# A change to a kernel

A Trainium2 kernel in raw Bass. Each change is traced through the code before it is run; then its result is given, and at the end why.

## The inputs

From the reference program:

~~~python
D_MODEL = 1024
BATCH = 1
SEQ = 256
DEPTH = 2
HEAD_DIM = 64
ROPE_DIM = HEAD_DIM // 4
ROPE_THETA = 500000.0
Q_BLOCK = 128
FOX_HEADS = D_MODEL // (2 * HEAD_DIM)
NSA_HEADS = D_MODEL // (2 * HEAD_DIM)
NSA_KV_GROUPS = 2
NSA_HPG = NSA_HEADS // NSA_KV_GROUPS
CMP_BLOCK = 32
CMP_STRIDE = 16
CMP_HIDDEN = 2 * HEAD_DIM
SLC_BLOCK = 64
SLC_TOPK = 16
WINDOW = 512
DIFF_HEADS = D_MODEL // (2 * HEAD_DIM)
MEM_TOKENS = 256
MEM_HEADS = 4
D_FF = 256 * math.ceil(8 * D_MODEL / 3 / 256)
N_EVEN = (DEPTH + 1) // 2
N_ODD = DEPTH // 2
RMS_EPS = 1e-6
FOX_W = FOX_HEADS * HEAD_DIM
NSA_W = NSA_HEADS * HEAD_DIM
NSA_KV_W = NSA_KV_GROUPS * HEAD_DIM
EVEN_SPLITS = (FOX_W, FOX_W, FOX_W, FOX_HEADS, NSA_W) + (NSA_KV_W,) * 6 + (3 * NSA_HEADS,)
EVEN_IN = sum(EVEN_SPLITS)
MIX_W = FOX_W + NSA_W
DIFF_QK_W = DIFF_HEADS * 2 * HEAD_DIM
DIFF_V_W = DIFF_HEADS * 2 * HEAD_DIM
ODD_IN = 2 * DIFF_QK_W + DIFF_V_W
MEM_W = MEM_HEADS * HEAD_DIM
GRID_W = 64
EPS = 1e-6
NA_HEADS = 8
def setup_inputs(seed=0):
    out = dict(first_inputs(seed))
    for name, value in second_inputs(seed + 1).items():
        if name != "x":
            out[name + "_2"] = value
    return out
def setup_inputs(seed=0):
    import zlib
    import numpy as np
    out = dict(_drawn_inputs(seed))
    spreads = {}
    factors = {'ev_cmp_pos_k': 8.0,
     'ev_cmp_pos_v': 3.152,
     'od_subln_g': 4.622,
     'ffn1_norm_2': 4.678,
     'na_q_norm_2': 8.0,
     'na_k_norm_2': 8.0,
     'na_rpb_2': 26.411,
     'gla_gf_bias_2': 55.808,
     'gla_gb_bias_2': 57.512,
     'gla_out_norm_2': 7.679,
     'mla_cq_norm_2': 8.0,
     'mla_ckv_norm_2': 6.295,
     'mla_q_norm_2': 8.0,
     'mla_k_norm_2': 8.0,
     'ffn2_norm_2': 4.799,
     'gla_gf_up_2': 8.0,
     'gla_gb_up_2': 8.0}
    for name, (base, spread) in spreads.items():
        noise = np.random.default_rng([zlib.crc32(name.encode()), seed]).standard_normal(out[name].shape)
        drawn = base * np.exp(spread * noise) if base else spread * noise
        out[name] = __import__('jax').numpy.asarray(drawn.astype(out[name].dtype))
    for name, factor in factors.items():
        out[name] = (out[name] * factor).astype(out[name].dtype)
    return out
~~~

## The kernel

This version passes the check below. Parts that the changes do not touch are left out, as marked.

~~~python
import itertools
import math
from collections import namedtuple
from contextlib import ExitStack
import numpy as np
import concourse.bass as bass
from concourse import mybir
F32 = mybir.dt.float32
F32R = mybir.dt.float32r
BF16 = mybir.dt.bfloat16
I32 = mybir.dt.int32
ALU = mybir.AluOpType
ACT = mybir.ActivationFunctionType
AX = mybir.AxisListType
P = 128
T = 256
TT = T // P
D = 1024
KD = D // P
# ... lines 20 to 28 left out
NC = (T - CMP_BLOCK) // CMP_STRIDE + 1
D_FF = 2816
# ... lines 31 to 43 left out
GRID_W = 64
NA_H = 8
# ... lines 46 to 68 left out
TBL_W = TBL_HI - TBL_LO
SLOT = 2048
RAW_SLOTS = 6
# ... lines 72 to 77 stand in the diff
    p = np.arange(P)
    t = np.arange(T)
    parts = {}
# ... lines 81 to 102 left out
    half = MLA_ROPE // 2
# ... lines 104 to 115 left out
        arrays.append(np.concatenate(cols, axis=1))
# ... lines 117 to 152 left out
    def up(self, k=1):
        self.n += k
        return self.sem, k
    def now(self):
        return self.sem, self.n
Marks = namedtuple("Marks", "pe act dve pool")
Norm = namedtuple("Norm", "turn split rest")
class Bank:
# ... lines 161 to 164 left out
        self.drained = start
# ... lines 166 to 169 left out
    def drained(self, mark):
# ... lines 171 to 185 left out
class Unit:
    def __init__(self, shape, parts, split=True):
        self.shape, self.parts, self.split = shape, parts, split
        self.used = self.landed = None
        self.whole = self.own = False
# ... lines 191 to 196 stand in the diff
    units = []
    nk = W.shape[0] // P
    for c, n in chunks:
# ... lines 200 to 202 left out
        for k0 in range(0, nk, kk):
# ... lines 204 to 206 left out
def memory_units(wk, wv):
    units = []
    for k0 in range(0, KD, KD // 2):
        src = [w[k0 * P:(k0 + KD // 2) * P, :].rearrange("(k p) n -> p k n", p=P) for w in (wk, wv)]
        units.append(Unit((KD // 2, 2 * MEM_H * HD), lambda v, src=src: [
            (v[:, :, 0:MEM_H * HD], src[0]), (v[:, :, MEM_H * HD:2 * MEM_H * HD], src[1])]))
# ... lines 213 to 234 stand in the diff
            later = memory_units(a["ca_wk"][1], a["ca_wv"][1])
            units += memory_units(a["ca_wk"][0], a["ca_wv"][0]) + later[0:1]
            for m in "kv":
# ... lines 238 to 241 left out
        else:
            units += gemm_units(a["od_w_in"][0], DIFF_CHUNKS)
            units += half_units(a["od_w_out"][0], 0) + half_units(a["od_w_out"][0], KD // 2)
        units += gemm_units(a["ca_wq"][l], chunked(MEM_H * HD))
# ... lines 246 to 256 stand in the diff
        units += gates[1][:half] + gemm_units(a["mla_w_uq_2"][l], MLA_CHUNKS) + gates[1][half:]
# ... lines 258 to 265 stand in the diff
        place = {"next": -(-nc.sbuf_base // 32) * 32}
        def sb(name, shape, dt=F32, over=None):
            size = -(-int(np.prod(shape[1:])) * (2 if dt is BF16 else 4) // 32) * 32
# ... lines 269 to 279 left out
        h_hi = sb("h_hi", [P, KD, T], F32R)
        h_lo = sb("h_lo", [P, KD, T], F32R)
        hT2 = sb("hT2", [P, KD, T])
        o_buf = sb("o_buf", [P, TT, D])
        early = sb("early", [P, a["early"].shape[1]], over=("o_buf", 0))
        sq = sb("sq", [P, TT, D])
        z = sb("z", [P, TT, ZC["gates"]])
        FF_N = 2 * TT * FF_CHUNK
        ff_hid = sb("ff_hid", [P, 2, TT, FF_CHUNK], over=("z", 0))
        ff_silu = sb("ff_silu", [P, 2, TT, FF_CHUNK], over=("z", FF_N))
# ... lines 290 to 292 left out
        qT = sb("qT", [P, KD, T])
        kT = sb("kT", [P, KD, T])
        cq_hi = sb("cq_hi", [P, 2, T], F32R, over=("z", 768))
        cq_lo = sb("cq_lo", [P, 2, T], F32R, over=("z", ZC["gates"] + 768))
        y_hi = sb("y_hi", [P, KD // 2, T], F32R, over=("hT2", 0))
# ... lines 298 to 303 stand in the diff
        gain = sb("gain", [P, TT, D])
        oT_hi = sb("oT_hi", [P, KD // 2, T], F32R, over=("o_buf", D))
        oT_lo = sb("oT_lo", [P, KD // 2, T], F32R)
# ... lines 307 to 314 left out
        up = sb("up", [GLA_RANK + 1, 2, T])
# ... lines 316 to 327 left out
        pe_did = signal("pe_did")
        act_did = signal("act_did")
        dve_did = signal("dve_did")
# ... lines 331 to 334 left out
        more_landed = signal("more_landed")
        late_landed = signal("late_landed")
        gain_landed = [signal(f"gain_landed{i}") for i in range(4)]
# ... lines 338 to 344 stand in the diff
            u.slot, u.before = n % HI_SLOTS, rounds[n - HI_SLOTS] if n >= HI_SLOTS else None
        banks = [Bank(ctx.enter_context(nc.psum_tensor(f"bank{i}", [P, 512], F32)), dve_did.now()) for i in range(8)]
        turn = {"evac": 0, "gain": 0, "taken": 0, "loaded": 0, "parted": 0,
                "normed": [pool_did.now()] * TT, "under way": iter(()), "gentle": False, "steps": 0, "lag": LAG}
        own_units = [u for u in units if u.own]
        block = ctx.enter_context(nc.Block())
        def C(name, shape=None, rows_=P):
# ... lines 352 to 354 left out
        ident = C("ident")
# ... lines 356 to 363 left out
        def fill(n=1):
            while n > 0 and fillers:
                if next(fillers[0], None) is None:
                    fillers.pop(0)
                    continue
                n -= 1
                turn["steps"] += 1
# ... lines 371 to 385 stand in the diff
            u.asked = turn["steps"]
        def part(i, pieces=1):
            u = split_units[i]
            n = u.shape[0] * u.shape[1]
            hi = own_hi[:, 0:n] if u.own else w_hi[:, u.slot, 0:n]
            u.hi = hi.rearrange("p (a b) -> p a b", a=u.shape[0])
            raw_, lo_ = (v.rearrange("p a b -> p (a b)") for v in (u.raw, u.lo))
            def low(cs, rounded):
# ... lines 394 to 399 stand in the diff
                u.pieces.append((cs.stop, u.parted))
            behind = None
            for p0 in range(0, n, n // pieces):
                cs = slice(p0, p0 + n // pieces)
                @block.scalar
                def _(act):
                    act.wait_ge(*u.landed)
# ... lines 407 to 411 left out
                    elif u.before is not None:
                        act.wait_ge(*u.before.used)
                    act.copy(hi[:, cs], raw_[:, cs]).then_inc(*act_did.up())
# ... lines 415 to 422 left out
                yield True
        def load_first(n):
            for _ in range(n):
# ... lines 426 to 436 stand in the diff
                return True
            if u.before.used is None:
# ... lines 439 to 445 left out
                turn["loaded"] += 1
        def prepare_steps(pieces=1):
# ... lines 448 to 454 stand in the diff
                    pass
        def trickle(n=1):
# ... lines 457 to 460 left out
        def take(ahead=True, pieces=1):
# ... lines 462 to 474 left out
        def to_T(nblk, src, dst, width=P, scale=None, group=2, dst_lo=None, ready=None, fills=0, after=None,
                 times=None):
# ... lines 477 to 481 left out
        def to_T_steps(groups, nblk, src, dst, width=P, scale=None, group=2, dst_lo=None, ready=None, after=None,
                       times=None):
            before = marks() if after is None else after
            for b0 in range(0, nblk, group):
# ... lines 486 to 525 left out
                def _(act):
# ... lines 527 to 533 left out
                    elif scale is None:
                        act.copy(dst(b0, n), ps).then_inc(*act_did.up())
# ... lines 536 to 545 left out
                def _(dve):
                    dve.wait_ge(*act_did.now())
                    if scale is None:
                        dve.tensor_tensor(dst_lo(b0, n), ps, dst(b0, n).bitcast(F32),
                                          ALU.subtract).then_inc(*dve_did.up())
                    else:
                        for b in range(n):
                            dve.scalar_tensor_tensor(dst_lo(b0 + b, 1), ps[:, b:b + 1, :], scale(b0 + b),
                                                     dst(b0 + b, 1).bitcast(F32), ALU.mult,
                                                     ALU.subtract).then_inc(*dve_did.up())
# ... lines 556 to 562 left out
        def unit_steps(h, k0, u, nk, c, n, pair, there, evac, at=None):
# ... lines 564 to 566 left out
        def tile_steps(tt, h, k0, u, nk, c, n, pair, there, evac, at=None):
# ... lines 568 to 571 left out
            for ka in range(0, kk, step):
                last = ka + step == kk
                @block.tensor
                def _(pe):
                    if there is not None and (ka == 0 or there(k0 + ka + step) is not there(k0 + ka)):
                        turned = there(k0 + ka + step)
# ... lines 578 to 601 left out
        def gemm_steps(h, nk, chunks, evac, ready, by_block=False):
            if isinstance(ready, Marks):
                ready = Ready([ready], nk)
            for c, n in chunks:
                pair = [next_bank() for _ in range(TT)]
# ... lines 607 to 634 left out
        def gemm_by_tile(h, nk, chunks, evac, ready):
            whole = []
            for at, (c, n) in enumerate(chunks):
                pair = banks[4 + 2 * at:6 + 2 * at]
# ... lines 639 to 646 left out
        def gemm(h, nk, chunks, evac, ready=None):
# ... lines 648 to 685 left out
            def _(dve):
                if squared is not None:
                    dve.wait_ge(*squared)
                dve.wait_ge(*dve_did.now())
                dve.tensor_scalar(dst, dst, scale, eps, ALU.mult, ALU.add).then_inc(*dve_did.up())
            @block.gpsimd
            def _(pool):
                pool.wait_ge(*dve_did.now())
                pool.tensor_tensor(dst, dst, C("minus_half")[:, 0:n], ALU.pow).then_inc(*pool_did.up())
# ... lines 695 to 731 left out
        def scale_heads(dst, src, r, heads):
            w = src.shape[3]
            def part(eng, tt):
                return eng.tensor_tensor(dst[:, tt], src[:, tt],
                                         r[:, tt * heads:(tt + 1) * heads].unsqueeze(2).broadcast_to([P, heads, w]),
                                         ALU.mult)
# ... lines 738 to 755 left out
        def attention(groups, pT, after=None, plan=None):
# ... lines 757 to 766 left out
            def scores(i):
# ... lines 768 to 772 left out
                def _(pe):
# ... lines 774 to 784 left out
                    for tt in range(TT):
                        pairs = [g["qk"](j, tt) for j in range(2)]
                        for m in range(len(pairs[0])):
                            for j in range(2):
                                l, r = pairs[j][m]
                                mm = pe.matmul(tile(i, j, tt), l, r, start=(m == 0 and (tt == 0 or not masked)),
# ... lines 791 to 795 left out
                    if masked:
                        for j in range(2):
                            w = g["mask"].shape[2]
                            mm = pe.matmul(diagonal(i, j) if w == P else view(i, j)[:, :, 0:w], bf_ident[:, :], g["mask"],
# ... lines 800 to 872 left out
            def normed(i):
# ... lines 874 to 876 left out
                sums, recip = js[:, 8:12], js[:, 12:16]
# ... lines 878 to 900 left out
            def turned(i):
# ... lines 902 to 904 left out
                for j in range(2):
                    bank = next_bank()
                    @block.tensor
                    def _(pe):
                        pe.wait_ge(*bank.drained)
                        pe.wait_ge(*s["normed"][j])
# ... lines 911 to 916 left out
            def copied(i):
# ... lines 918 to 920 left out
                def _(act):
                    act.wait_ge(*s["turned"][0])
                    act.copy(pT[0:kw, 0, 0:w], s["tbanks"][0].t[0:kw, 0:w]).then_inc(*act_did.up())
                s["tbanks"][0].drained = act_did.now()
                @block.vector
                def _(dve):
                    dve.wait_ge(*s["turned"][1])
                    dve.tensor_copy(pT[0:kw, 1, 0:w], s["tbanks"][1].t[0:kw, 0:w]).then_inc(*dve_did.up())
                s["tbanks"][1].drained = dve_did.now()
            def summed(i):
                g, s = groups[i], st[i]
                kw = g["kw"]
                first = g.get("first", True)
# ... lines 934 to 970 left out
                if g["by"] == "rows":
                    @block.scalar
                    def _(act):
                        act.wait_ge(*full)
                        act.copy(g["out"], bank.t[:, 0:TT * P].rearrange("p (t w) -> p t w", t=TT)).then_inc(*act_did.up())
                    bank.drained = act_did.now()
                    return
                hi, lo = g["out"]
                w = T if g["by"] == "halves" else 2 * T
                @block.scalar
                def _(act):
                    act.wait_ge(*full)
                    act.copy(hi, bank.t[:, 0:w]).then_inc(*act_did.up())
                @block.vector
                def _(dve):
                    dve.wait_ge(*act_did.now())
                    dve.tensor_tensor(lo, bank.t[:, 0:w], hi.bitcast(F32), ALU.subtract).then_inc(*dve_did.up())
# ... lines 988 to 991 left out
            def begin(i):
# ... lines 993 to 1024 left out
        def ffn(ready, r, finish, following=None):
            before = marks()
            NF = D_FF // FF_CHUNK
# ... lines 1028 to 1033 stand in the diff
                def _(pe):
                    if k0 == 0:
                        for tt in tiles:
                            pe.wait_ge(*pair[c % 2][tt].drained)
                    pe.wait_ge(*u.parted)
# ... lines 1039 to 1050 left out
            def hidden(c, tiles=range(TT)):
                full = pe_did.now()
                for tt in tiles:
                    bank = pair[c % 2][tt]
                    @block.scalar
                    def _(act):
                        act.wait_ge(*full)
                        if c >= 2:
                            act.wait_ge(*hid_done[(c - 2, tt)])
                        elif c == 0:
                            act.wait_ge(*before.dve)
                            act.wait_ge(*turn["normed"][tt])
# ... lines 1063 to 1065 left out
                    def _(dve):
                        dve.wait_ge(*act_did.now())
                        dve.wait_ge(*turn["normed"][tt])
                        if c >= 2:
                            dve.wait_ge(*turned[c - 2])
# ... lines 1071 to 1080 stand in the diff
                            m = pe.transpose(bank.t[:, (b * TT + tt) * P:(b * TT + tt + 1) * P],
                                             ff_hid[:, c % 2, tt, b * P:(b + 1) * P], ident)
                    m.then_inc(*pe_did.up())
# ... lines 1084 to 1086 left out
                def _(act):
                    act.wait_ge(*turned[c])
                    if c >= 2:
                        act.wait_ge(*down_done[c - 2])
                    act.copy(ff_hi[:, c % 2, :, :], ps).then_inc(*act_did.up())
                @block.vector
                def _(dve):
                    dve.wait_ge(*act_did.now())
                    dve.tensor_tensor(ff_lo[:, c % 2, :, :], ps, ff_hi[:, c % 2, :, :].bitcast(F32),
                                      ALU.subtract).then_inc(*dve_did.up())
                split[c] = bank.drained = dve_did.now()
            def down(c, u, blocks=range(KB)):
                @block.tensor
                def _(pe):
# ... lines 1101 to 1103 left out
                    pe.wait_ge(*split[c])
                    pe.wait_ge(*u.parted)
                    for b in blocks:
                        for tt in range(TT):
                            ts_ = slice(tt * P, (tt + 1) * P)
                            for half in range(2):
                                m = three_products(pe, acc[tt * 2 + half].t[:, :], ff_hi[:, c % 2, b, ts_],
                                                   ff_lo[:, c % 2, b, ts_], u, b, slice(half * 512, (half + 1) * 512),
                                                   c == 0 and b == 0, c == NF - 1 and b == KB - 1)
                    m.then_inc(*pe_did.up())
# ... lines 1114 to 1119 stand in the diff
                def _(pe):
                    pe.wait_ge(*split[NF - 1])
                    pe.wait_ge(*u.parted)
# ... lines 1123 to 1130 left out
            first = [take(ahead=False), take(ahead=False)]
            for tt in range(TT):
                gate_up(0, first[0], 0, [tt])
                if tt == 0:
                    ready.later(banks[4:8])
# ... lines 1136 to 1156 stand in the diff
                    for done in [last_down(u, tt, half) for half in range(2)]:
                        finish(*done)
                return None
# ... lines 1160 to 1180 left out
        def add_half(tt, c, n, bank, full):
            @block.vector
            def _(dve):
                dve.wait_ge(*full)
                dve.wait_ge(*squares_read["x"])
                xs = x[:, tt, c:c + n]
                dve.scalar_tensor_tensor(xs, bank.t[:, :], 0.5, xs, ALU.mult, ALU.add).then_inc(*dve_did.up())
# ... lines 1188 to 1190 left out
        def begin_norm(src, col, r):
# ... lines 1192 to 1208 left out
            def split_half(tt, half, full, at_):
                ts_ = slice(tt * P, (tt + 1) * P)
                for q in (2 * half, 2 * half + 1):
# ... lines 1212 to 1220 left out
                    def _(dve):
                        dve.wait_ge(*act_did.now())
                        for b in range(2):
                            dve.scalar_tensor_tensor(h_lo[:, k0 + b, ts_], bank.t[:, b * P:(b + 1) * P], gains[b],
                                                     h_hi[:, k0 + b, ts_].bitcast(F32), ALU.mult,
                                                     ALU.subtract).then_inc(*dve_did.up())
# ... lines 1227 to 1238 left out
            first = {}
            def turn_first():
                first["full"], first["at"] = turn_tile(0, banks[0:4])
# ... lines 1242 to 1271 left out
        def load_gain(src):
# ... lines 1273 to 1275 left out
            def _(sp):
                sp.wait_ge(*gain_used[g])
                sp.dma_start(gain[:, g, :], src.partition_broadcast(P)).then_inc(*gain_landed[g].up(16))
# ... lines 1279 to 1281 left out
        class Sublayer:
# ... lines 1283 to 1285 left out
            def leave(self, tt, c, n, bank, full):
# ... lines 1287 to 1304 left out
                def end():
# ... lines 1306 to 1309 left out
            def summed(self, tt):
                @block.vector
                def _(dve):
                    dve.wait_ge(*self.squared)
                    dve.scalar_tensor_tensor(stat[:, 60 + tt:61 + tt], stat[:, 56 + tt:57 + tt], EPS,
                                             stat[:, 58 + tt:59 + tt], ALU.add, ALU.add).then_inc(*dve_did.up())
                @block.gpsimd
                def _(pool):
                    pool.wait_ge(*dve_did.now())
                    pool.tensor_tensor(stat[:, 60 + tt:61 + tt], stat[:, 60 + tt:61 + tt], C("minus_half")[:, 0:1],
                                       ALU.pow).then_inc(*pool_did.up())
                self.powered[tt] = pool_did.now()
            def multiply(self, tt, c, bank, squared):
                gv, landed, _ = self.gain
# ... lines 1324 to 1344 left out
        def blocks_of(hi, lo, n, first=0):
# ... lines 1346 to 1358 left out
        def _(sp):
            sp.dma_start(x[:, 0, :], a["x"][0, 0:P, :]).then_inc(*const_landed.up(16))
        landed = const_landed.now()
        load_first(1)
        @block.sync
        def _(sp):
            sp.dma_start(x[:, 1, :], a["x"][0, P:T, :]).then_inc(*second_landed.up(16))
# ... lines 1366 to 1368 left out
        def _(sp):
            sp.dma_start(const[:, FIRST:CONST_N], a["const"][:, FIRST:CONST_N]).then_inc(*more_landed.up(16))
        load_first(2)
        @block.sync
        def _(sp):
            sp.dma_start(early[:, :], a["early"]).then_inc(*late_landed.up(16))
            for at_, m in ((0, "k"), (HD, "k"), (2 * HD, "v")):
                sp.dma_start(w2_kv[:, at_:at_ + HD], a[f"ev_cmp_w2_{m}"][0]).then_inc(*late_landed.up(16))
            sp.dma_start(gate[:, :, :], a["mem"][0].rearrange("(t p) d -> p t d", p=P)).then_inc(*late_landed.up(16))
# ... lines 1378 to 1389 left out
        def _(dve):
            dve.wait_ge(*landed)
        @block.gpsimd
        def _(pool):
            pool.memset(rs[:, :], 1.0).then_inc(*pool_did.up())
        @block.scalar
        def _(act):
            act.wait_ge(*pool_did.now())
            act.activation(small[:, 0:1], rs[:, 31:32], ACT.Copy, scale=1.0).then_inc(*act_did.up())
            act.wait_ge(*landed)
        @block.gpsimd
        def _(pool):
            pool.wait_ge(*landed)
        bank = next_bank()
        @block.tensor
        def _(pe):
            pe.wait_ge(*landed)
            for tile in range(2):
                m = pe.transpose(bank.t[:, tile * P:(tile + 1) * P], rows[:, tile, :], ident)
            m.then_inc(*pe_did.up())
        full = pe_did.now()
# ... lines 1411 to 1419 left out
        bank.drained = dve_did.now()
        @block.scalar
        def _(act):
            act.wait_ge(*bank.drained)
        def rotate(v, heads, half, cos, sin, work=sq, before=None):
            x1, x2 = v[:, :, :, 0:half], v[:, :, :, half:2 * half]
            shape = [P, TT, heads, half]
# ... lines 1427 to 1470 left out
        def _(dve):
            dve.tensor_copy(bf_ident[:, :], ident).then_inc(*dve_did.up())
# ... lines 1473 to 1483 left out
            def _(dve):
                dve.wait_ge(*more_landed.now())
                dve.tensor_copy(bf_causal[:, :], causal[:, 0:P]).then_inc(*dve_did.up())
                dve.tensor_copy(bf_short[:, 0:TT * NC], C("cmp")).then_inc(*dve_did.up())
# ... lines 1488 to 1494 left out
        hi = float(np.float32(6.28125))
# ... lines 1496 to 1552 left out
        def memory_multiply(l, k0, at):
# ... lines 1554 to 1557 left out
            def keep(tt, c, n, bank, full):
                r = rs[:, 28 + tt:29 + tt]
                @block.scalar
                def _(act):
                    act.wait_ge(*full)
                    act.wait_ge(*mem_marks["normed"])
                    act.activation(memory_kv[l][:, tt, :], bank.t[:, 0:n], ACT.Copy, scale=r).then_inc(*act_did.up())
# ... lines 1565 to 1577 left out
        def out_steps(acc, h, k0, ready, leave=None):
# ... lines 1579 to 1586 left out
        def half_of_o(k0, after, scale=None):
# ... lines 1588 to 1592 left out
        def even_mixer(post_gain):
# ... lines 1594 to 1610 left out
                def _(dve):
                    dve.wait_ge(*logged)
                    for m in range(3):
                        dve.tensor_copy(lf3[:, :, 32 * m:32 * m + FOX_H], lfs).then_inc(*dve_did.up())
# ... lines 1615 to 1696 left out
            def compress():
# ... lines 1698 to 1707 left out
                for m, name in enumerate(("kc", "vc")):
                    for g in range(2):
                        bank = next_bank()
                        @block.tensor
                        def _(pe):
# ... lines 1713 to 1719 left out
                            for tt in range(TT):
                                src = z[:, tt, EV[name] + g * HD:EV[name] + (g + 1) * HD]
                                mm = pe.matmul(bank.t[HD:P, 0:T], src, C("shift", (TT,))[:, tt, :],
# ... lines 1723 to 1725 left out
                        def _(dve):
                            dve.wait_ge(*pe_did.now())
                            dve.tensor_copy(wins[m][:, g, :], bank.t[:, 0:T]).then_inc(*dve_did.up())
# ... lines 1729 to 1732 left out
                for m in range(2):
# ... lines 1734 to 1736 left out
                    def _(pe):
# ... lines 1738 to 1741 left out
                        for l in range(NL):
                            mm = pe.matmul(bank.t[:, 0:3 * NC].rearrange("p (g c) -> p g c", g=3), cw1.raw[:, l, :],
# ... lines 1744 to 1749 left out
                    def _(dve):
                        dve.wait_ge(*before.pool)
                        dve.wait_ge(*pe_did.now())
                        dve.tensor_copy(pos_h, bank.t[:, 2 * NC:2 * NC + 1]).then_inc(*dve_did.up())
# ... lines 1754 to 1760 left out
                    def _(act):
                        act.wait_ge(*positioned)
                        act.activation(hidden, bank.t[:, 0:2 * NC], ACT.Gelu_apprx_tanh,
                                       bias=sq[:, 0, 64 + m:65 + m]).then_inc(*act_did.up())
# ... lines 1765 to 1944 left out
                def _(dve):
                    dve.wait_ge(*squared)
                    for tt in range(TT):
                        dve.tensor_reduce(r[:, tt * HH:(tt + 1) * HH], v[:, tt], AX.X, ALU.add).then_inc(*dve_did.up())
# ... lines 1949 to 1976 left out
            first_half = out_steps(acc, h_in, 0, there["half"])
# ... lines 1978 to 2028 left out
                    def _(dve):
                        dve.wait_ge(*pe_did.now())
                        dve.tensor_scalar(qT[:, 0:PAIRS, ts_], ps, HD ** -0.5, None, ALU.mult).then_inc(*dve_did.up())
# ... lines 2032 to 2034 left out
                    def _(act):
                        act.wait_ge(*pe_did.now())
                        act.activation(qT[:, 0:PAIRS, ts_], ps, ACT.Copy, scale=HD ** -0.5).then_inc(*act_did.up())
# ... lines 2038 to 2102 left out
                    def _(act):
                        act.wait_ge(*full)
                        act.copy(pT_of(tt, j), bank.t[:, :]).then_inc(*act_did.up())
# ... lines 2106 to 2108 left out
                def _(dve):
                    dve.wait_ge(*full)
                    dve.tensor_copy(pT_of(tt, j), bank.t[:, :]).then_inc(*dve_did.up())
# ... lines 2112 to 2129 left out
                def _(act):
                    act.wait_ge(*pe_did.now())
                    act.copy(h_hi[:, 0:PAIRS, ts_], ps).then_inc(*act_did.up())
                @block.vector
                def _(dve):
                    dve.wait_ge(*act_did.now())
                    dve.tensor_tensor(h_lo[:, 0:PAIRS, ts_], ps, h_hi[:, 0:PAIRS, ts_].bitcast(F32),
                                      ALU.subtract).then_inc(*dve_did.up())
# ... lines 2138 to 2253 left out
            def _(pool):
                pool.wait_ge(*got)
                for tt in range(TT):
                    pool.tensor_tensor(bias_h[s][:, tt, :], bias_h[s][:, tt, :], C("na"), ALU.add).then_inc(
                        *pool_did.up())
# ... lines 2259 to 2261 left out
            def _(act):
                act.wait_ge(*after.pe)
                act.wait_ge(*after.act)
                act.wait_ge(*after.dve)
                act.activation(dst, src, ACT.Silu).then_inc(*act_did.up())
        gate_there, gate_used, mixed, last = {}, {}, {}, {}
        def start_gates(before, chunks=chunked(D)):
# ... lines 2269 to 2292 left out
                def _(pool):
                    pool.wait_ge(*dve_did.now())
                    pool.wait_ge(*mixed[(tt, c)])
                    pool.tensor_tensor(sum_, sum_, mine, ALU.add).then_inc(*pool_did.up())
# ... lines 2297 to 2462 left out
            def _(act):
                act.wait_ge(*pe_did.now())
                act.wait_ge(*before.dve)
                act.activation(dec, bank.t[:, 0:16], ACT.Exp).then_inc(*act_did.up())
# ... lines 2467 to 2641 left out
            def _(act):
                act.wait_ge(*summed.pe)
                act.wait_ge(*summed.dve)
                for tt in range(TT):
                    act.activation(squares[:, tt], ov[:, tt], ACT.Square).then_inc(*act_did.up())
# ... lines 2647 to 2965 left out
~~~

## The check

Each version is built for the chip and then run in the instruction-level simulator with its race detector on. The run must end, and the outputs must be finite and agree with the reference within bounds. A version can fail by a data race, a semaphore race, a deadlock, NaN or inf, wrong values, a read of memory that it has not written, or a refusal by the build. The simulator fills memory that was never written with NaN and refuses most reads of bytes that still belong to an earlier tile.

## Change 1, to the kernel above

~~~diff
--- before.py
+++ after.py
@@ -72,6 +72,7 @@
 HI_SLOTS = 3
 LAG = 1
 FF_CHUNK = 256
+FAST_PAIRS = (4, 8)
 PIECES = 4
 GLA_FILLS = (4, 8, 12, 4)
 def constants():
@@ -191,6 +192,10 @@
         self.opened = self.before = None
         self.at = self.asked = 0
         self.pieces = []
+        self.slot_before = self.place = None
+        self.pieces_n = 1
+        self.last_sum = None
+        self.summed = True
     def parted_upto(self, k):
         return next(mark for end, mark in self.pieces if end >= k * self.shape[1])
 def gemm_units(W, chunks):
@@ -213,22 +218,51 @@
     return units
 def half_units(W, k0):
     return gemm_units(W[k0 * P:(k0 + KD // 2) * P, :], chunked(D))
+Seven = namedtuple("Seven", "b11 b12 b21 b22 t1 t2 t3 t4")
 def ffn_units(wg, wu, wd):
-    units = []
     chunks = wd.shape[0] // FF_CHUNK
-    for c in range(chunks + 1):
-        if c < chunks:
-            for k0 in range(0, KD, KD // 2):
-                src = [w[k0 * P:(k0 + KD // 2) * P, c * FF_CHUNK:(c + 1) * FF_CHUNK].rearrange(
-                    "(k p) n -> p k n", p=P) for w in (wg, wu)]
-                units.append(Unit((KD // 2, 2 * FF_CHUNK), lambda v, src=src: [
-                    (v[:, :, 0:FF_CHUNK], src[0]), (v[:, :, FF_CHUNK:2 * FF_CHUNK], src[1])]))
-        if c >= 1:
-            src = wd[(c - 1) * FF_CHUNK:c * FF_CHUNK, :].rearrange("(k p) n -> p k n", p=P)
-            units.append(Unit((FF_CHUNK // P, D), lambda v, src=src: [(v, src)]))
-    return units
+    def gate_up(c, k0):
+        src = [w[k0 * P:(k0 + KD // 2) * P, c * FF_CHUNK:(c + 1) * FF_CHUNK].rearrange(
+            "(k p) n -> p k n", p=P) for w in (wg, wu)]
+        return Unit((KD // 2, 2 * FF_CHUNK), lambda v: [
+            (v[:, :, 0:FF_CHUNK], src[0]), (v[:, :, FF_CHUNK:2 * FF_CHUNK], src[1])])
+    def down(c):
+        src = wd[c * FF_CHUNK:(c + 1) * FF_CHUNK, :].rearrange("(k p) n -> p k n", p=P)
+        return Unit((FF_CHUNK // P, D), lambda v: [(v, src)])
+    loads, takes, sevens, owed, c = [], [], {}, [], 0
+    while c < chunks:
+        if c in FAST_PAIRS:
+            b11, b21, b12, b22 = [gate_up(c + m, k0) for m in range(2) for k0 in (0, KD // 2)]
+            t1, t2, t3, t4 = [Unit(b11.shape, None) for _ in range(4)]
+            for u in (b11, b21, b22, t1, t2, t3, t4):
+                u.summed, u.pieces_n = False, 2
+            sevens[c] = Seven(b11, b12, b21, b22, t1, t2, t3, t4)
+            before = down(c - 1)
+            loads += [b11, b12, b22, b21, before]
+            takes += [b11, t1, t2, b21, before, t3, t4, b22]
+            owed = [c, c + 1]
+            c += 2
+            continue
+        both = [gate_up(c, 0), gate_up(c, KD // 2)]
+        both += [down(m) for m in owed]
+        loads += both
+        takes += both
+        owed = [] if c + 1 in FAST_PAIRS else [c]
+        c += 1
+    both = [down(m) for m in owed]
+    return loads + both, takes + both, sevens
 def weight_stream(a):
-    units = []
+    loads, takes, sevens, units = [], [], [], []
+    def flush():
+        loads.extend(units)
+        takes.extend(units)
+        units.clear()
+    def feed_forward(*w):
+        flush()
+        first, second, third = ffn_units(*w)
+        loads.extend(first)
+        takes.extend(second)
+        sevens.append(third)
     for l in range(DEPTH):
         if l % 2 == 0:
             units += gemm_units(a["ev_w_in"][0], FOX_CHUNKS + NSA_CHUNKS)
@@ -246,11 +280,11 @@
         units[-1].own = True
         src = a["ca_wo"][l].rearrange("(k p) n -> p k n", p=P)
         units.append(Unit((MEM_H * HD // P, D), lambda v, src=src: [(v, src)]))
-        units += ffn_units(a["ffn_wg"][l], a["ffn_wu"][l], a["ffn_wd"][l])
+        feed_forward(a["ffn_wg"][l], a["ffn_wu"][l], a["ffn_wd"][l])
     for l in range(DEPTH):
         w_in = a["w_in_2"][l]
         gates = [gemm_units(w_in, [(ZC["gates"] + i * D + c, n) for c, n in chunked(D)]) for i in range(3)]
-        units += ffn_units(a["ffn1_w1_2"][l], a["ffn1_w3_2"][l], a["ffn1_w2_2"][l])
+        feed_forward(a["ffn1_w1_2"][l], a["ffn1_w3_2"][l], a["ffn1_w2_2"][l])
         units += gemm_units(w_in, IN_CHUNKS)
         units += gates[0] + gemm_units(a["w_br_na_2"][l], chunked(D))
         half = len(gates[1]) // 2
@@ -258,8 +292,8 @@
         units += gemm_units(a["mla_w_ukv_2"][l], chunked(MLA_H * (MLA_NOPE + MLA_V)))
         units += gemm_units(a["w_br_gla_2"][l], chunked(D)) + gates[2] + gemm_units(a["w_br_mla_2"][l], chunked(D))
         units += half_units(a["w_out_2"][l], 0) + half_units(a["w_out_2"][l], KD // 2)
-        units += ffn_units(a["ffn2_w1_2"][l], a["ffn2_w3_2"][l], a["ffn2_w2_2"][l])
-    return units
+        feed_forward(a["ffn2_w1_2"][l], a["ffn2_w3_2"][l], a["ffn2_w2_2"][l])
+    return loads, takes, sevens
 def program(nc, a, const_where, col_of, out):
     ctx = ExitStack()
     with ctx:
@@ -298,6 +332,14 @@
         y_lo = sb("y_lo", [P, KD // 2, T], F32R, over=("hT2", KD // 2 * T))
         own_hi = sb("own_hi", [P, SLOT], F32R, over=("hT2", 0))
         tmp = sb("tmp", [P, TT, D])
+        hn = sb("hn", [P, KD, T], over=("tmp", 0))
+        extra = [sb(f"extra_{name}", [P, SLOT], over=(name, 0)) for name in ("hT2", "o_buf", "tmp")]
+        extra_lo = [sb(f"extra_lo_{name}", [P, SLOT], F32R, over=(name, 0)) for name in ("hT2", "o_buf", "tmp")]
+        mixed_hi = sb("mixed_hi", [P, 7, KD // 2, P], F32R, over=("qT", 0))
+        mixed_raw = sb("mixed_raw", [P, 4, KD // 2, P], over=("z", 4 * FF_N))
+        mixed_lo = sb("mixed_lo", [P, 6, KD // 2, P], F32R, over=("z", 4 * FF_N))
+        mixed_last = sb("mixed_last", [P, KD // 2, P], F32R, over=("kT", KD * T - KD // 2 * P))
+        parts_of = sb("parts_of", [P, 4, 2 * FF_CHUNK], over=("sq", 0))
         raw = sb("raw", [P, RAW_SLOTS, SLOT])
         w_lo = sb("w_lo", [P, RAW_SLOTS, SLOT], F32R, over=("raw", 0))
         w_hi = sb("w_hi", [P, HI_SLOTS, SLOT], F32R)
@@ -338,7 +380,9 @@
         slot_landed = [signal(f"slot_landed{i}") for i in range(RAW_SLOTS)]
         out_landed = signal("out_landed")
         misc_landed = signal("misc_landed")
-        units = weight_stream(a)
+        loads, units, sevens = weight_stream(a)
+        for n, u in enumerate(loads):
+            u.place, u.slot_before = n % RAW_SLOTS, loads[n - RAW_SLOTS] if n >= RAW_SLOTS else None
         split_units = [u for u in units if u.split]
         rounds = [u for u in split_units if not u.own]
         for n, u in enumerate(rounds):
@@ -371,15 +415,15 @@
                 if turn["gentle"]:
                     trickle()
         def load(i):
-            u = units[i]
+            u = loads[i]
             n = u.shape[0] * u.shape[1]
-            slot = i % RAW_SLOTS
+            slot = u.place
             u.raw = raw[:, slot, 0:n].rearrange("p (a b) -> p a b", a=u.shape[0])
             u.lo = w_lo[:, slot, 0:n].rearrange("p (a b) -> p a b", a=u.shape[0])
             @block.sync
             def _(sp):
-                if i >= RAW_SLOTS:
-                    sp.wait_ge(*units[i - RAW_SLOTS].used)
+                if u.slot_before is not None:
+                    sp.wait_ge(*u.slot_before.used)
                 for dst, src in u.parts(u.raw):
                     sp.dma_start(dst, src).then_inc(*slot_landed[slot].up(16))
             u.landed = slot_landed[slot].now()
@@ -394,6 +438,8 @@
                 @block.vector
                 def _(dve):
                     dve.wait_ge(*rounded)
+                    if u.last_sum is not None:
+                        dve.wait_ge(*u.last_sum)
                     dve.tensor_tensor(lo_[:, cs], raw_[:, cs], hi[:, cs].bitcast(F32), ALU.subtract).then_inc(
                         *dve_did.up())
                 u.parted = dve_did.now()
@@ -426,11 +472,13 @@
                 load(turn["loaded"])
                 turn["loaded"] += 1
         def slot_free(n):
-            return n < len(units) and (n < RAW_SLOTS or units[n - RAW_SLOTS].used is not None)
+            return n < len(loads) and (loads[n].slot_before is None or loads[n].slot_before.used is not None)
         def may_part(n):
             if n >= len(split_units) or split_units[n].landed is None:
                 return False
             u = split_units[n]
+            if not u.summed:
+                return False
             if u.own:
                 return u.opened is not None
             if u.before is None:
@@ -448,7 +496,7 @@
             load_more()
             while may_part(turn["parted"]):
                 turn["parted"] += 1
-                yield from part(turn["parted"] - 1, pieces)
+                yield from part(turn["parted"] - 1, max(pieces, split_units[turn["parted"] - 1].pieces_n))
         def prepare(pieces=1):
             for steps in (turn["under way"], prepare_steps(pieces)):
                 for _ in steps:
@@ -1028,6 +1076,7 @@
             KB = FF_CHUNK // P
             pair = [banks[0:2], banks[2:4]]
             acc = banks[4:8]
+            seven = sevens.pop(0)
             hid_done, turned, split, down_done = {}, {}, {}, {}
             def gate_up(c, u, k0, tiles=range(TT)):
                 @block.tensor
@@ -1071,10 +1120,12 @@
                         dve.scalar_tensor_tensor(ff_hid[:, c % 2, tt, :], bank.t[:, FF_CHUNK:2 * FF_CHUNK], r(tt),
                                                  ff_silu[:, c % 2, tt, :], ALU.mult, ALU.mult).then_inc(*dve_did.up())
                     hid_done[(c, tt)] = bank.drained = dve_did.now()
-            def transposes(c):
-                bank = pair[c % 2][0]
+            def transposes(c, named=None):
+                bank = named or pair[c % 2][0]
                 @block.tensor
                 def _(pe):
+                    if named is not None:
+                        pe.wait_ge(*bank.drained)
                     pe.wait_ge(*hid_done[(c, 1)])
                     for b in range(KB):
                         for tt in range(TT):
@@ -1114,6 +1165,179 @@
                 down_done[c] = pe_did.now()
                 if blocks[-1] == KB - 1:
                     u.used = down_done[c]
+            mixing = {}
+            def token_scales():
+                bank = banks[7]
+                @block.tensor
+                def _(pe):
+                    pe.wait_ge(*bank.drained)
+                    for tt in range(TT):
+                        pe.wait_ge(*turn["normed"][tt])
+                        m = pe.matmul(bank.t[:, tt * P:(tt + 1) * P], r(tt).broadcast_to([P, P]), ident,
+                                      start=True, stop=True)
+                    m.then_inc(*pe_did.up())
+                spread = pe_did.now()
+                @block.vector
+                def _(dve):
+                    dve.wait_ge(*before.pe)
+                    dve.wait_ge(*before.act)
+                    dve.wait_ge(*before.pool)
+                    dve.tensor_tensor(hn[:, :, :], h_hi[:, :, :].bitcast(F32), h_lo[:, :, :].bitcast(F32),
+                                      ALU.add).then_inc(*dve_did.up())
+                    dve.wait_ge(*spread)
+                    dve.wait_ge(*dve_did.now())
+                    dve.tensor_tensor(hn[:, :, :], hn[:, :, :],
+                                      bank.t[:, 0:T].unsqueeze(1).broadcast_to([P, KD, T]),
+                                      ALU.mult).then_inc(*dve_did.up())
+                bank.drained = mixing["scaled"] = dve_did.now()
+            def quarter(tt, half):
+                return hn[:, half * (KD // 2):(half + 1) * (KD // 2), tt * P:(tt + 1) * P]
+            def mix_tokens():
+                s1, s2, s3, s4 = (mixed_raw[:, m, :, :] for m in range(4))
+                @block.vector
+                def _(dve):
+                    dve.wait_ge(*mixing["scaled"])
+                    dve.tensor_tensor(s1, quarter(1, 0), quarter(1, 1), ALU.add).then_inc(*dve_did.up())
+                    dve.tensor_tensor(s3, quarter(0, 0), quarter(1, 0), ALU.subtract).then_inc(*dve_did.up())
+                    dve.wait_ge(*dve_did.now())
+                    dve.tensor_tensor(s2, s1, quarter(0, 0), ALU.subtract).then_inc(*dve_did.up())
+                    dve.wait_ge(*dve_did.now())
+                    dve.tensor_tensor(s4, quarter(0, 1), s2, ALU.subtract).then_inc(*dve_did.up())
+                sums = dve_did.now()
+                @block.scalar
+                def _(act):
+                    act.wait_ge(*before.pe)
+                    act.wait_ge(*before.dve)
+                    act.wait_ge(*before.pool)
+                    act.wait_ge(*mixing["scaled"])
+                    act.copy(mixed_hi[:, 4:6, :, :].rearrange("p a b n -> p (a b) n"),
+                             hn[:, :, 0:P]).then_inc(*act_did.up())
+                    act.copy(mixed_hi[:, 6, :, :], quarter(1, 1)).then_inc(*act_did.up())
+                    act.wait_ge(*sums)
+                    act.copy(mixed_hi[:, 0:4, :, :], mixed_raw[:, :, :, :]).then_inc(*act_did.up())
+                mixing["rounded"] = act_did.now()
+            def split_tokens():
+                @block.vector
+                def _(dve):
+                    dve.wait_ge(*mixing["rounded"])
+                    dve.tensor_tensor(mixed_lo[:, 4:6, :, :].rearrange("p a b n -> p (a b) n"), hn[:, :, 0:P],
+                                      mixed_hi[:, 4:6, :, :].rearrange("p a b n -> p (a b) n").bitcast(F32),
+                                      ALU.subtract).then_inc(*dve_did.up())
+                    dve.tensor_tensor(mixed_last[:, :, :], quarter(1, 1), mixed_hi[:, 6, :, :].bitcast(F32),
+                                      ALU.subtract).then_inc(*dve_did.up())
+                    dve.tensor_tensor(mixed_lo[:, 0:4, :, :], mixed_raw[:, :, :, :],
+                                      mixed_hi[:, 0:4, :, :].bitcast(F32), ALU.subtract).then_inc(*dve_did.up())
+                mixing["split"] = dve_did.now()
+            def place_sums(g):
+                for u, m in ((g.t1, 0), (g.t2, 1), (g.t4, 2)):
+                    u.raw, u.lo = (v[:, :].rearrange("p (a b) -> p a b", a=u.shape[0]) for v in (extra[m], extra_lo[m]))
+                g.t3.raw, g.t3.lo = g.b12.raw, g.b12.lo
+            def weight_sum(u, one, other, op, *landed):
+                @block.vector
+                def _(dve):
+                    for mark in landed:
+                        dve.wait_ge(*mark)
+                    dve.tensor_tensor(u.raw, one.raw, other.raw, op).then_inc(*dve_did.up())
+                u.landed = dve_did.now()
+            def first_sum(g):
+                place_sums(g)
+                weight_sum(g.t1, g.b12, g.b11, ALU.subtract, g.b12.landed, g.b11.landed,
+                           mixing["split"], mixing.get("multiplied", before.pe))
+                g.t1.summed = True
+            def middle_sums(g):
+                weight_sum(g.t3, g.b22, g.b12, ALU.subtract, g.b22.landed)
+                weight_sum(g.t2, g.t3, g.b11, ALU.add, g.t3.landed)
+                for u in (g.b11, g.b22, g.t3):
+                    u.summed, u.last_sum = True, dve_did.now()
+                g.t1.last_sum = dve_did.now()
+            def last_sum(g):
+                weight_sum(g.t4, g.b21, g.t2, ALU.subtract, g.b21.landed, g.t2.landed)
+                for u in (g.b21, g.t2, g.t4):
+                    u.summed, u.last_sum = True, dve_did.now()
+            MIXED = {"s1": 0, "s2": 1, "s3": 2, "s4": 3, "a11": 4, "a12": 5, "a22": 6}
+            def product(name, u, bank, waits, first=True):
+                m = MIXED[name]
+                lo = mixed_last[:, :, :] if m == 6 else mixed_lo[:, m, :, :]
+                @block.tensor
+                def _(pe):
+                    pe.wait_ge(*mixing["split"])
+                    for mark in waits:
+                        pe.wait_ge(*mark)
+                    pe.wait_ge(*u.parted)
+                    for k in range(KD // 2):
+                        hi, low = mixed_hi[:, m, k, :], lo[:, k, :]
+                        begin, end = first and k == 0, k == KD // 2 - 1
+                        pe.matmul(bank.t[:, :], hi, u.hi[:, k, :], start=begin, stop=False, skip_group_check=True)
+                        pe.matmul(bank.t[:, :], hi, u.lo[:, k, :], start=False, stop=False, skip_group_check=True)
+                        mm = pe.matmul(bank.t[:, :], low, u.hi[:, k, :], start=False, stop=end, skip_group_check=True)
+                    mm.then_inc(*pe_did.up())
+                u.used = pe_did.now()
+            def keep(m, bank):
+                @block.scalar
+                def _(act):
+                    act.wait_ge(*pe_did.now())
+                    act.wait_ge(*before.dve)
+                    if mixing.get("taken", {}).get(m) is not None:
+                        act.wait_ge(*mixing["taken"][m])
+                    act.copy(parts_of[:, m, :], bank.t[:, :]).then_inc(*act_did.up())
+                return act_did.now()
+            def joined(c, tt, m, into, kept, bank, full):
+                out_, part_ = parts_of[:, into, :], parts_of[:, m, :]
+                @block.vector
+                def _(dve):
+                    dve.wait_ge(*kept)
+                    dve.wait_ge(*full)
+                    dve.tensor_tensor(out_, part_, bank.t[:, :], ALU.add).then_inc(*dve_did.up())
+                sums = dve_did.now()
+                @block.scalar
+                def _(act):
+                    act.wait_ge(*sums)
+                    act.wait_ge(*hid_done[(c - 2, tt)])
+                    act.activation(ff_silu[:, c % 2, tt, :], out_[:, 0:FF_CHUNK], ACT.Silu).then_inc(*act_did.up())
+                active = act_did.now()
+                def multiply():
+                    @block.vector
+                    def _(dve):
+                        dve.wait_ge(*active)
+                        dve.wait_ge(*turned[c - 2])
+                        dve.tensor_tensor(ff_hid[:, c % 2, tt, :], out_[:, FF_CHUNK:2 * FF_CHUNK],
+                                          ff_silu[:, c % 2, tt, :], ALU.mult).then_inc(*dve_did.up())
+                    hid_done[(c, tt)] = dve_did.now()
+                    mixing.setdefault("taken", {})[into] = dve_did.now()
+                return sums, multiply
+            def fast_pair(c, g):
+                (a_, f_), (e_, d_) = pair[c % 2], pair[(c + 1) % 2]
+                take()
+                product("a11", g.b11, a_, [a_.drained])
+                s1 = keep(0, a_)
+                take()
+                product("s1", g.t1, d_, [d_.drained])
+                fifth = pe_did.now()
+                transposes(c - 1)
+                take()
+                product("s2", g.t2, a_, [s1], False)
+                s16 = keep(1, a_)
+                take()
+                product("a12", g.b21, f_, [f_.drained])
+                f_.drained, multiply = joined(c, 0, 0, 0, s1, f_, pe_did.now())
+                down(c - 1, take())
+                multiply()
+                take()
+                product("s3", g.t3, a_, [s16], False)
+                g.b12.used = g.t3.used
+                s167 = keep(2, a_)
+                a_.drained = s167
+                fifth_read, multiply = joined(c + 1, 1, 2, 3, s167, d_, fifth)
+                take()
+                product("a22", g.t4, e_, [e_.drained])
+                multiply()
+                e_.drained, multiply = joined(c, 1, 2, 2, s167, e_, pe_did.now())
+                take()
+                product("s4", g.b22, d_, [fifth_read], False)
+                multiply()
+                d_.drained, multiply = joined(c + 1, 0, 1, 1, s16, d_, pe_did.now())
+                multiply()
+                mixing["multiplied"] = pe_did.now()
             def last_down(u, tt, half):
                 bank, ts_ = acc[tt * 2 + half], slice(tt * P, (tt + 1) * P)
                 @block.tensor
@@ -1136,21 +1360,41 @@
                     prepare()
                 gate_up(0, first[1], KD // 2, [tt])
                 hidden(0, [tt])
-            for c in range(1, NF + 1):
-                if c < NF:
-                    gate_up(c, take(), 0)
-                if 1 <= c < NF:
-                    transposes(c - 1)
-                if c < NF:
-                    gate_up(c, take(), KD // 2)
-                    hidden(c)
+            c = 1
+            while c < NF:
+                if c in FAST_PAIRS:
+                    fast_pair(c, seven[c])
+                    c += 2
+                    continue
+                follows = c - 2 in FAST_PAIRS
+                g = seven.get(c + 1)
+                gate_up(c, take(), 0)
+                if c == 1:
+                    token_scales()
+                if g is not None:
+                    first_sum(g)
+                transposes(c - 2 if follows else c - 1, pair[(c + 1) % 2][1] if follows else None)
+                if c == 2:
+                    mix_tokens()
+                if g is not None:
+                    middle_sums(g)
+                gate_up(c, take(), KD // 2)
+                if g is not None:
+                    last_sum(g)
+                hidden(c)
+                if c == 2:
+                    split_tokens()
+                if follows:
+                    transposes(c - 1, pair[(c + 1) % 2][0])
+                    down(c - 2, take())
                 if c == NF - 1:
                     u = take()
                     down(c - 1, u, range(KB // 2))
                     transposes(c)
                     down(c - 1, u, range(KB // 2, KB))
-                elif c < NF:
+                else:
                     down(c - 1, take())
+                c += 1
             if following is None:
                 u = take(pieces=PIECES)
                 for tt in range(TT):
~~~

### Trace

1. Hunks in order.
 - `FAST_PAIRS = (4, 8)`; `Unit` gains `slot_before`, `place`, `pieces_n`, `last_sum`, `summed`.
 - `ffn_units` returns a load order, a take order and `sevens`; `weight_stream` collects all three.
 - New overlays: `hn`, `extra[2]` on tmp; `extra[0]` on hT2; `extra[1]` on o_buf; `mixed_hi` on qT and kT; `mixed_raw`/`mixed_lo` on z; `mixed_last` on kT; `parts_of` on sq.
 - `load`, `slot_free` use `loads`; `part` waits on `last_sum`; `may_part` tests `summed`.
 - `transposes` takes a named bank.
 - New helpers cover token scales, token mixing, weight sums, seven products, keeps and joins. The chunk loop becomes a `while`.

2. Does the algebra hold? Let A11=quarter(0,0), A12=quarter(0,1), A21=quarter(1,0), A22=quarter(1,1). s1=A21+A22, s2=s1-A11, s3=A11-A21, s4=A12-s2. t1=b12-b11, t3=b22-b12, t2=t3+b11=b22-t1, t4=b21-t2. Bank `a_` goes P1, then P1+P6, then +P7. (c,0)=P1+a12·b21. (c+1,1)=the sum in `a_`+P5. (c,1) adds a22·(b21-t2), the right sign. `d_` holds P5+P3 and joins kept part 1. This is Winograd's scheme and all four outputs are right.

3. Do takes match the stream? NF=11. c=0: two gates. c=1: gates and down 0. c=3: gates and down 2. The pair at 4 takes b11,t1,t2,b21,down 3,t3,t4,b22, exactly the order in `fast_pair`. c=6: gates, down 4, down 5; the loop does `down(c - 2, take())`, then `down(c - 1, take())`. c=7 and pair 8 repeat. c=10: gates, down 8, down 9; then down 10. Orders agree.

4. Are loads available for sums? Number g3_0 as k: g3_4=k+1, d2=k+2, b11=k+3, b12=k+4, b22=k+5, b21=k+6. b22 reuses the slot of k-1=down(1), used at c=2. b21 reuses g3_0, used before `take()` for g3_4, ahead of `last_sum`. `g.b12.used = g.t3.used` frees k+10 (down 4), needed only at c=6. No cycle shows; the body of `take` is left out.

5. Raw and low parts share bytes. Can a split destroy b11 before t2 reads it? `if not u.summed: return False` prevents it until `middle_sums`; `dve.wait_ge(*u.last_sum)` orders the subtraction. t2 waits on `g.t3.landed`. These hold.

6. Overlays: hn is 8*256=2048 floats, as tmp. mixed_hi is 7*4*128=3584 floats: 2048 of qT and 1536 of kT; mixed_last begins at kT float 1536. parts_of is 4*512=2048, as sq. mixed_lo ends at z float 4096+3072=7168; the size of z is in a left-out line. t4 overwrites hn only after `mixing["split"]`, which `first_sum` awaits.

7. Does hn read h of tile 1 in order? Its h_lo writes come after `before`. `hidden(0, [1])` has the vector wait on an activation that waited on tile 1's matmuls, which should have awaited both parts of h (those lines are left out). The h_hi writes are awaited by `split_half` on the same vector queue.

8. `token_scales`: the plain matmul of broadcast r and ident gives r[n] on every partition. Bank 7 is awaited, and `bank.drained` is updated before down(0). The vector reads one PSUM operand. Legal. The float32r operands are written through float32r views by copies or subtractions, so rounding is provided.

9. PSUM in the pair at c=4: a_,f_=banks 0,1; e_,d_=banks 2,3. `product("s2", ..., False)` waits on s1, s3 on s16, s4 on `fifth_read`; nothing else starts a group in a_ or d_ between, as transposes(3) uses e_. The has_written bits, cleared by a starting matmul in that bank per the Trainium skill's PSUM page, stay set, so the later products add.

10. parts_of reuse: `mixing["taken"]` guards keeps in pair 8. Part 3 is written by the vector after the previous multiply waited on its Silu. ff_silu waits on hid_done of c-2, ff_hid on turned[c-2]; turned[3] exists because transposes(3) is issued before the joins for 5.

11. Is `hid_done[(c, 1)]` still the later tile? Of the `hid_done` marks, `transposes` waits only `pe.wait_ge(*hid_done[(c, 1)])`, and it reads both tiles of ff_hid. In `hidden`, tile 1 is last. In `fast_pair` the multiplies run (4,0), (5,1), (4,1), (5,0). For chunk 4 tile 1 is last, fine. For chunk 5 tile 1 is written two multiplies before tile 0. So transposes(5) has no own wait for ff_hid[:,1,0,:].

12. Does another PE wait cover it? At c=6, transposes(4) waits d_.drained, which is `sums` of (5,0), one vector instruction before its multiply. transposes(5) waits e_.drained, the sum for (4,1), earlier still. gate_up(6) waits a_.drained (a scalar mark) and f_.drained (older), plus the `parted` marks of g6_0 and g6_4. Only g6_4's mark might lie after the multiply.

13. When is g6_4 split? Rounds end t3,t4,b22,g6_0,g6_4; with HI_SLOTS=3 its `before` is t4, whose `used` is set by product a22. Its raw slot is b11's, free long before. So `may_part` accepts it at `take()` for b22, ahead of multiply (4,1) and multiply (5,0). If `take` splits ahead at once, as its `ahead` argument and the placing of the sums suggest, the mark is too small. The next splits (down 4, down 5) are awaited only by downs after transposes(5). The body of `take` is left out, so a deferred split could supply the cover by accident.

14. Would time order it? gate_up(6) is long and likely hides it, so values would be right, but a count not waited on is no order to the race detector. The same gap recurs at chunk 9 read at c=10.

15. Weighing: algebra, stream, slots and PSUM groups close. The riskiest access is PE reading ff_hid tile 0 of chunk 5, guarded by tile 1's mark although tile 0 is multiplied last. The forecast is a data race there, unless the unseen `take` leaves g6_4's split until after that multiply.

Verdict before the run: it fails with a data race (chance of passing: 36 in 100).

### Result

The version failed with a data race.

~~~text
RaceCondition: Single-core race (core 0)
READ(ff_hid_58) without proper synchronization with prior op WRITE(ff_hid_58) which is DVE instruction #507, but this READ is only synchronized with DVE instructions through #506.
Prior Instruction I-5977 : DVE TensorTensor wait:S[pe_did]>=195 out=[dt.float32@ff_hid_58_set+512:[[1024, 128], [1, 256]]] in=[dt.float32@parts_of_82_set+768:[[2048, 128], [1, 256]], dt.float32@ff_silu_59_set+512:[[1024, 128], [1, 256]]] op=AluOpType.mult  update:S[dve_did]++1
Current Instruction I-6113 :  PE Matmult wait:S[dve_did]>=502 out=[dt.float32@bank2_set:[[512, 128], [1, 128]]] in=[dt.float32@const_49_set:[[1593, 128], [1, 128]], dt.float32@ff_hid_58_set+512:[[1024, 128], [1, 128]]] start_tensor_calc=True stop_tensor_calc=True is_transpose=True tile_size=(128, 128) tile_position=(0, 0) 
~~~

## Trying a fix

Step 11 found this fault: DVE #507 is the product for chunk 5, tile 0 (`ff_hid` offset 512), while the reading transpose waits for `dve_did` 502 and is covered only through #506. `transposes` must wait for both tiles, which also mends chunk 9.

~~~diff
--- before.py
+++ after.py
@@ -1127,5 +1127,6 @@
                     if named is not None:
                         pe.wait_ge(*bank.drained)
-                    pe.wait_ge(*hid_done[(c, 1)])
+                    for tt in range(TT):
+                        pe.wait_ge(*hid_done[(c, tt)])
                     for b in range(KB):
                         for tt in range(TT):
~~~

Both marks exist whenever `transposes` is issued, and the vector products depend only on PE work issued earlier, so the added wait closes the race at chunks 5 and 9 without a cycle. It changes no count or space. The remaining risk is a second fault the stop hid: overlays on `sq`, `tmp` or `o_buf` against left-out users, or the error bounds after six feed-forward passes. Passing is likelier than not. Chance of passing: 70 in 100.

The patched version passed the check.

The patched version passes, so in the simulator every tile that `transposes` reads is now ordered; it was not run on a chip. The patch cures the fault and gives up no printed overlap: after `hidden` the wait for tile 0 is already implied by tile 1, and after `fast_pair` it is the missing order for the pair's second chunk, whose tile 0 is multiplied last; for the first chunk tile 1 still implies it. That it was also needed at chunk 9 is not proven, since no run tested that chunk alone.

## Why change 1 failed

The rule that decides the case comes from the message and from the architecture page of the Trainium skill: a read must be synchronized with the write that it consumes, and engines order each other only through semaphores. In the old kernel one mark covered both tiles, because `hidden` multiplies tile 0, then tile 1, on the vector queue.

On a chip no semaphore wait holds PE back from stale `ff_hid`. The long `gate_up` probably hides it, but that is timing (not run).

The trace in hindsight. The forecast was right, by the right cause. Steps 11 and 12 decided it, and both hold.

Step 13 rested on the left-out body of `take`; the result settles it: no split that PE awaited before the read lay after the multiply. Step 6 left the size of z open and step 7 rested on omitted waits. The patched version keeps those lines and passes, so in the simulator they hold. Step 14's estimate that time hides the race was not run on a chip, and its claim for chunk 9 was not tested alone.

To carry over. When a change reorders the writes of a buffer's parts, check every reader that waits on only one part's mark. By itself that mark covers the rest only if their writes come earlier on the same in-order queue or are ordered before it by waits. Otherwise the reader needs another wait that covers them.
